# Attention-phase rework of the two-layer kernel: first-tap buffer moved into the FFN activation area, late convolution work spread over more steps, exp table warmed beforehand

A Trainium2 kernel in raw Bass, reviewed for correctness before it was run.

## The reference

~~~python
import jax, jax.numpy as jnp
from jax import lax
import numpy as np
D_MODEL = 1024
BATCH = 1
SEQ = 512
DEPTH = 2
DEC_BATCH = 8
DEC_SEQ = 16
PAST_LEN = 256
CHUNK = 64
N_HEADS = 8
HEAD_DIM = 64
ATT_W = N_HEADS * HEAD_DIM
IDX_HEADS = 4
IDX_DIM = 64
TOPK_MAX = 256
CONV_W = 512
CONV_K = 3
D_FF = 2816
Q_BLOCK = 64
ROPE_THETA = 10000.0
EPS = 1e-6
NEG = -1e30
IDX_SCALE = (IDX_DIM ** -0.5) * (IDX_HEADS ** -0.5)
IN_SIZES = (ATT_W, ATT_W, ATT_W, IDX_HEADS * IDX_DIM, IDX_DIM, IDX_HEADS, CONV_W, CONV_W, CONV_W, 2 * D_MODEL)
W_IN_COLS = sum(IN_SIZES)
kernel_name = 'dsa_shortconv_macaron_stream_step'
def rms_norm(x, g):
    xf = x.astype(jnp.float32)
    y = xf * lax.rsqrt(jnp.mean(xf * xf, axis=-1, keepdims=True) + EPS)
    return (y * g.astype(jnp.float32)).astype(x.dtype)
def half_swiglu(x, g, w_up, w_down):
    h = rms_norm(x, g)
    a, b = jnp.split(h @ w_up, 2, axis=-1)
    return x + 0.5 * ((jax.nn.silu(a) * b) @ w_down)
def rope(x, pos):
    half = x.shape[-1] // 2
    freqs = ROPE_THETA ** (-jnp.arange(half, dtype=jnp.float32) / half)
    ang = pos.astype(jnp.float32)[:, None] * freqs[None, :]
    cos = jnp.cos(ang)[:, None, :]
    sin = jnp.sin(ang)[:, None, :]
    xf = x.astype(jnp.float32)
    x1, x2 = xf[..., :half], xf[..., half:]
    return jnp.concatenate([x1 * cos - x2 * sin, x1 * sin + x2 * cos], axis=-1).astype(x.dtype)
def dsa_attend(q, qi, wi, k_all, v_all, ki_all, q_pos, k_pos, top_k):
    B = q.shape[0]
    s_idx = jnp.einsum('bthd,bsd->bths', qi, ki_all).astype(jnp.float32)
    score = jnp.einsum('bths,bth->bts', jax.nn.relu(s_idx), wi.astype(jnp.float32)) * IDX_SCALE
    q_chunk = q_pos // CHUNK
    k_chunk = k_pos // CHUNK
    adm = k_chunk[None, :] <= q_chunk[:, None]
    score = jnp.where(adm[None], score, NEG)
    _, idx = lax.top_k(score, top_k)
    valid = k_chunk[idx] <= q_chunk[None, :, None]
    bidx = jnp.arange(B)[:, None, None]
    k_sel = k_all[bidx, idx]
    v_sel = v_all[bidx, idx]
    logits = jnp.einsum('bthd,btkhd->bhtk', q, k_sel).astype(jnp.float32) * (HEAD_DIM ** -0.5)
    logits = jnp.where(valid[:, None], logits, NEG)
    p = jax.nn.softmax(logits, axis=-1).astype(v_sel.dtype)
    return jnp.einsum('bhtk,btkhd->bthd', p, v_sel)
def sparse_attention(q, qi, wi, k_all, v_all, ki_all, q_pos, k_pos, top_k):
    B, T = q.shape[0], q.shape[1]
    if T <= Q_BLOCK:
        return dsa_attend(q, qi, wi, k_all, v_all, ki_all, q_pos, k_pos, top_k)
    nb = T // Q_BLOCK
    def blk(a):
        return jnp.moveaxis(a.reshape((B, nb, Q_BLOCK) + a.shape[2:]), 1, 0)
    xs = (blk(q), blk(qi), blk(wi), q_pos.reshape(nb, Q_BLOCK))
    out = lax.map(lambda s: dsa_attend(s[0], s[1], s[2], k_all, v_all, ki_all, s[3], k_pos, top_k), xs)
    return jnp.moveaxis(out, 0, 1).reshape(B, T, N_HEADS, HEAD_DIM)
def split_cols(p):
    offs = []
    acc = 0
    for s in IN_SIZES[:-1]:
        acc += s
        offs.append(acc)
    return jnp.split(p, offs, axis=-1)
def layer(x, pos, k_past, v_past, ki_past, conv_past,
          ffn1_norm, ffn1_up, ffn1_down, mix_norm, w_in, conv_w, w_branch, w_out,
          ffn2_norm, ffn2_up, ffn2_down):
    B, T, _ = x.shape
    x = half_swiglu(x, ffn1_norm, ffn1_up, ffn1_down)
    h = rms_norm(x, mix_norm)
    q, k, v, qi, ki, wi, cb, cc, cx, gates = split_cols(h @ w_in)
    q = rope(q.reshape(B, T, N_HEADS, HEAD_DIM), pos)
    k = rope(k.reshape(B, T, N_HEADS, HEAD_DIM), pos)
    v = v.reshape(B, T, N_HEADS, HEAD_DIM)
    qi = rope(qi.reshape(B, T, IDX_HEADS, IDX_DIM), pos)
    ki = rope(ki[:, :, None, :], pos)[:, :, 0, :]
    u = cc * cx
    if k_past is None:
        k_all, v_all, ki_all = k, v, ki
        k_pos = pos
        conv_prev = jnp.zeros((B, CONV_K - 1, CONV_W), u.dtype)
    else:
        k_all = jnp.concatenate([k_past, k], axis=1)
        v_all = jnp.concatenate([v_past, v], axis=1)
        ki_all = jnp.concatenate([ki_past, ki], axis=1)
        k_pos = jnp.arange(k_all.shape[1])
        conv_prev = conv_past
    top_k = min(TOPK_MAX, k_all.shape[1] // 4)
    o_att = sparse_attention(q, qi, wi, k_all, v_all, ki_all, pos, k_pos, top_k).reshape(B, T, ATT_W)
    u_pad = jnp.concatenate([conv_prev, u], axis=1)
    y_conv = conv_w[0] * u_pad[:, 0:T]
    for j in range(1, CONV_K):
        y_conv = y_conv + conv_w[j] * u_pad[:, j:j + T]
    o_conv = cb * y_conv
    y_a = o_att @ w_branch[:ATT_W]
    y_b = o_conv @ w_branch[ATT_W:]
    g_a, g_b = jnp.split(jax.nn.sigmoid(gates), 2, axis=-1)
    x = x + (g_a * y_a + g_b * y_b) @ w_out
    x = half_swiglu(x, ffn2_norm, ffn2_up, ffn2_down)
    return x, k, v, ki, u_pad[:, -(CONV_K - 1):]
def setup_inputs(seed: int = 0) -> dict:
    key = jax.random.key(seed)
    ks = jax.random.split(key, 20)
    f = jnp.float32
    def w(k, shape, fan_in):
        return jax.random.normal(k, shape, f) * (fan_in ** -0.5)
    def gain(k, shape):
        return 1.0 + 0.01 * jax.random.normal(k, shape, f)
    return {
        'x_prompt': jax.random.normal(ks[0], (BATCH, SEQ, D_MODEL), f),
        'x_sample': jax.random.normal(ks[1], (DEC_BATCH, DEC_SEQ, D_MODEL), f),
        'cache_k': jax.random.normal(ks[2], (DEPTH, DEC_BATCH, PAST_LEN, N_HEADS, HEAD_DIM), f),
        'cache_v': jax.random.normal(ks[3], (DEPTH, DEC_BATCH, PAST_LEN, N_HEADS, HEAD_DIM), f),
        'cache_kidx': jax.random.normal(ks[4], (DEPTH, DEC_BATCH, PAST_LEN, IDX_DIM), f),
        'state_conv': jax.random.normal(ks[5], (DEPTH, DEC_BATCH, CONV_K - 1, CONV_W), f),
        'ffn1_norm': gain(ks[6], (DEPTH, D_MODEL)),
        'ffn1_up': w(ks[7], (DEPTH, D_MODEL, 2 * D_FF), D_MODEL),
        'ffn1_down': w(ks[8], (DEPTH, D_FF, D_MODEL), D_FF),
        'mix_norm': gain(ks[9], (DEPTH, D_MODEL)),
        'w_in': w(ks[10], (DEPTH, D_MODEL, W_IN_COLS), D_MODEL),
        'conv_w': w(ks[11], (DEPTH, CONV_K, CONV_W), CONV_K),
        'w_branch': w(ks[12], (DEPTH, ATT_W + CONV_W, D_MODEL), ATT_W),
        'w_out': w(ks[13], (DEPTH, D_MODEL, D_MODEL), D_MODEL),
        'ffn2_norm': gain(ks[14], (DEPTH, D_MODEL)),
        'ffn2_up': w(ks[15], (DEPTH, D_MODEL, 2 * D_FF), D_MODEL),
        'ffn2_down': w(ks[16], (DEPTH, D_FF, D_MODEL), D_FF),
        'final_norm': gain(ks[17], (D_MODEL,)),
    }
def reference(x_prompt, x_sample, cache_k, cache_v, cache_kidx, state_conv,
              ffn1_norm, ffn1_up, ffn1_down, mix_norm, w_in, conv_w, w_branch, w_out,
              ffn2_norm, ffn2_up, ffn2_down, final_norm):
    pos_p = jnp.arange(x_prompt.shape[1])
    pos_s = cache_k.shape[2] + jnp.arange(x_sample.shape[1])
    xp, xs = x_prompt, x_sample
    kp, vp, kip, cp = [], [], [], []
    kss, vss, kis, cs = [], [], [], []
    for i in range(DEPTH):
        wts = (ffn1_norm[i], ffn1_up[i], ffn1_down[i], mix_norm[i], w_in[i], conv_w[i],
               w_branch[i], w_out[i], ffn2_norm[i], ffn2_up[i], ffn2_down[i])
        xp, k1, v1, ki1, c1 = layer(xp, pos_p, None, None, None, None, *wts)
        xs, k2, v2, ki2, c2 = layer(xs, pos_s, cache_k[i], cache_v[i], cache_kidx[i], state_conv[i], *wts)
        kp.append(k1); vp.append(v1); kip.append(ki1); cp.append(c1)
        kss.append(k2); vss.append(v2); kis.append(ki2); cs.append(c2)
    y_prompt = rms_norm(xp, final_norm)
    y_sample = rms_norm(xs, final_norm)
    return (y_prompt, y_sample,
            jnp.stack(kp), jnp.stack(vp), jnp.stack(kip), jnp.stack(cp),
            jnp.stack(kss), jnp.stack(vss), jnp.stack(kis), jnp.stack(cs))
_drawn_inputs = setup_inputs
def setup_inputs(seed=0):
    import zlib
    import numpy as np
    out = dict(_drawn_inputs(seed))
    spreads = {}
    factors = {'ffn1_norm': 4.025,
     'ffn2_norm': 51.784,
     'final_norm': 188.797,
     'mix_norm': 3.648,
     'cache_k': 3.185,
     'cache_v': 4.357}
    for name, (base, spread) in spreads.items():
        noise = np.random.default_rng([zlib.crc32(name.encode()), seed]).standard_normal(out[name].shape)
        drawn = base * np.exp(spread * noise) if base else spread * noise
        out[name] = __import__('jax').numpy.asarray(drawn.astype(out[name].dtype))
    for name, factor in factors.items():
        out[name] = (out[name] * factor).astype(out[name].dtype)
    return out
~~~

## The kernel before

This version passed the check below.

Parts that the change does not touch are left out, as marked.

~~~python
from contextlib import ExitStack
import numpy as np
import concourse.bass as bass
from concourse import mybir
D_MODEL, SEQ, DEPTH, STREAMS, NEW, PAST = 1024, 512, 2, 8, 16, 256
HEADS, HD, ATT_W = 8, 64, 512
IDX_HEADS, CONV_W, D_FF = 4, 512, 2816
EPS = 1e-6
TOP_PROMPT = min(256, SEQ // 4)
TOP_STREAM = min(256, (PAST + NEW) // 4)
P = 128
T = SEQ + STREAMS * NEW
KEYS = PAST + NEW
HALF = T // 2
KB = D_MODEL // P
TT = T // P
FB = D_FF // P
GROUPS = [8, 7, 7]
AB = ATT_W // P
CB = CONV_W // P
FFN_TILES = 2 * FB + KB * len(GROUPS)
Q_AT, V_AT = 3, 3 + 2 * AB + 1
PROJ = V_AT + KB // 2 + 3 * CB
PROJ_RES = 3 + 2 * AB + 1 + 3 * CB
MIX_TILES = PROJ + 3 * KB + KB
FFN1_AT, MIX_AT, FFN2_AT = 0, FFN_TILES, FFN_TILES + MIX_TILES
GATE_AT = MIX_AT + PROJ
OUT_AT = GATE_AT + 3 * KB
TILES = 2 * FFN_TILES + MIX_TILES
MIX_RES, GATE_RES = FFN_TILES, FFN_TILES + PROJ_RES
OUT_RES, FFN2_RES = GATE_RES + 2 * KB, GATE_RES + 3 * KB
RESULTS = FFN2_RES + FFN_TILES
ALL_TILES = DEPTH * TILES
NEG = -1e30
TAKEN = -3.0e38
MASK = -float(2 ** 100)
IDX_UNITS = [(t, h) for t in (3, 2, 1) for h in range(IDX_HEADS)] + [(4, h) for h in range(IDX_HEADS)]
IDX_COLS = {1: 2 * P, 2: 3 * P, 3: 4 * P, 4: PAST + P}
SLOTS = IDX_COLS[4] + (-TOP_STREAM) % 8
ROUNDS = {1: TOP_PROMPT // 8, 2: TOP_PROMPT // 8, 3: TOP_PROMPT // 8, 4: (TOP_STREAM + 7) // 8}
NROUNDS = max(ROUNDS.values())
ATT_UNITS, ITEMS = [], []
# ... lines 43 to 48 left out
NU, NI, PAIRS = len(ATT_UNITS), len(ITEMS), HEADS // 2
ITEM_OF = [i for i, units in enumerate(ITEMS) for _ in units]
PROMPT_BEFORE = [sum(k == "prompt" for k, _, _ in ATT_UNITS[:u]) for u in range(NU)]
CONV_AT, CONV_RES = GATE_AT - 3 * CB, GATE_RES - 3 * CB
assert GATE_AT % 2 == TILES % 2 == RESULTS % 2 == MIX_AT % 2 == MIX_RES % 2 == CONV_AT % 2 == CONV_RES % 2 == 0
EARLY_CONV = 6
SPREAD_AFTER = 4
BEFORE_V = 5
LATE_CONV = 3 * CB - EARLY_CONV
PIECES = [[] for _ in range(NU + 3)]
# ... lines 59 to 61 left out
LATE_DONE = {_s: _t for _s in range(NU + 3) for _t, _c in PIECES[_s] if _c == KB - 1}
F = mybir.dt.float32
R = mybir.dt.float32r
B16 = mybir.dt.bfloat16
ALU = mybir.AluOpType
ACT = mybir.ActivationFunctionType
AX = mybir.AxisListType.X
def build(nc, wts, x_in, gains_in, cos_in, sin_in, ident_in, bmask_in, convw_in, state_in,
          kcache_in, vcache_in, kidx_in, y_out, k_out, v_out, ki_out, conv_out):
    ctx = ExitStack()
    with ctx:
# ... lines 73 to 121 left out
        wiT = at("wiT", [P, T], F, cache_at)
        scores = at("scores", [P, 9 * P], F, cache_at)
        s_scores = at("s_scores", [P, SLOTS], F, cache_at + 4 * 9 * P)
        ki_cache = at("ki_cache", [P, 4, PAST], F, cache_at + 4 * cache_words)
        qi_diag = at("qi_diag", [P, 2, P], F, cache_at + 4 * cache_words + 16 * PAST)
        assert 9 * P + SLOTS <= cache_words and 4 * PAST + 2 * P <= cache_words
        tmp, _ = new("tmp", [P, 3, T])
        prob, prob_at = new("prob", [P, 2, 4 * P])
        bmask_f = at("bmask_f", [P, P], F, prob_at)
        tap1 = at("tap1", [P, T], F, prob_at)
        prob3 = at("prob3", [P, 4 * P], F, mix_at + 10 * part)
        past = at("past", [P, CB + 1, STREAMS, 2], F, mix_at + 8 * part + 4096)
        probs = [prob[:, 0, :], prob[:, 1, :], prob3[:, :]]
        s_mask, _ = new("s_mask", [P, KEYS], B16)
        bmask, _ = new("bmask", [P, P], B16)
        ident, _ = new("ident", [P, P])
        ident_b, _ = new("ident_b", [P, P], B16)
        spread, _ = new("spread", [P, 2, HEADS, NEW], B16)
        ones, _ = new("ones", [P, 1])
# ... lines 141 to 144 left out
        tails, _ = new("tails", [P, CB, 2 + 2 * STREAMS])
        top8, _ = new("top8", [P, 4, 8])
        wi, _ = new("wi", [P, TT, IDX_HEADS])
        stats, _ = new("stats", [P, 3, TT])
        r_tok, _ = new("r_tok", [P, TT])
        neg_max, _ = new("neg_max", [P, 4])
        total, _ = new("total", [P, 4])
        inv, _ = new("inv", [P, 4])
        zero = total[:, 3:4]
        waited, _ = new("waited", [P, 4])
        lin = [ctx.enter_context(nc.psum_tensor(f"lin{i}", [P, 2, 512], F)) for i in range(2)]
        bank = ctx.enter_context(nc.psum_tensor("bank", [P, 4, 512], F))
        logit_banks = [bank[:, 0, :], bank[:, 1, :]]
        turn_banks = [bank[:, 2, :], lin[1][:, 1, :]]
        value_banks = [lin[1][:, 0, :]] + [bank[:, i, :] for i in range(4)]
        out_banks = [bank[:, 3, :], lin[1][:, 0, :]]
        def halves(ap):
            return ap.rearrange("p (a n) -> p a n", a=2)
        def res(slot):
            return lin[slot][:, :, 0:HALF]
        class Signal:
            def __init__(self, name, per_layer, ahead=0):
                self.sem = ctx.enter_context(nc.semaphore(name))
# ... lines 168 to 170 left out
        raw_in = [ctx.enter_context(nc.semaphore(f"raw_in{i}")) for i in range(2)]
        consts_in = ctx.enter_context(nc.semaphore("consts_in"))
        gains_landed = ctx.enter_context(nc.semaphore("gains_landed"))
        x_landed = [ctx.enter_context(nc.semaphore(f"x_landed{j}")) for j in range(KB)]
# ... lines 175 to 251 left out
        y_scaled = ctx.enter_context(nc.semaphore("y_scaled"))
        y_stored = ctx.enter_context(nc.semaphore("y_stored"))
        ident_in_place = ctx.enter_context(nc.semaphore("ident_in_place"))
        ones_set = ctx.enter_context(nc.semaphore("ones_set"))
        block = ctx.enter_context(nc.Block())
        NCONST = 2
# ... lines 258 to 273 left out
        def _(pool):
            def low(L, k, i=0, half=None):
                cols = slice(0, KB * P) if half is None else slice(half * KB * P // 2, (half + 1) * KB * P // 2)
                pool.wait_ge(hi_ready.sem, hi_ready.count(L, k + 1) + 2 * i)
# ... lines 278 to 288 left out
            def weigh_past(L, ct):
                st, sc, first = state[:, ct, :, :], past[:, ct, :, :], past[:, CB, :, 0:1]
                w = [convw[:, ct, i:i + 1].unsqueeze(2).to_broadcast([P, STREAMS, 2 - i]) for i in range(2)]
                if ct == 0:
                    pool.wait_ge(layer_in.sem, layer_in.count(L, 48))
                    pool.wait_ge(idx_products.sem, idx_products.count(L, len(IDX_UNITS)))
                else:
                    pool.wait_ge(conv_past.sem, conv_past.count(L, 4 * ct))
# ... lines 297 to 300 left out
            def convolve(L, ct):
                u0, u1, y = tmp[:, 1, :], tap1[:, :] if 3 * ct < EARLY_CONV else tmp[:, 0, :], tmp[:, 2, :]
                u0s, u1s, ys = [z[:, SEQ:T].rearrange("p (b t) -> p b t", t=NEW) for z in (u0, u1, y)]
                pool.wait_ge(conv_scaled.sem, conv_scaled.count(L, ct + 1))
                steps = [(y[:, 1:SEQ], u1[:, 0:SEQ - 1], 0), (ys[:, :, 1:NEW], u1s[:, :, 0:NEW - 1], 0),
                         (y[:, 2:SEQ], u0[:, 0:SEQ - 2], 1), (ys[:, :, 2:NEW], u0s[:, :, 0:NEW - 2], 2),
                         (ys[:, :, 0:2], past[:, ct, :, :], 4)]
                for out, src, after in steps:
                    if after:
                        pool.wait_ge(conv_step.sem, conv_step.count(L, 5 * ct + after))
                    if after == 4:
                        pool.wait_ge(conv_past.sem, conv_past.count(L, 4 * ct + 4))
                    nc.gpsimd.tensor_tensor(out, out, src, ALU.add).then_inc(conv_step.sem, 1)
            def gate_conv(L, ct):
                pool.wait_ge(conv_step.sem, conv_step.count(L, 5 * ct + 5))
                pool.wait_ge(evacuated.sem, evacuated.count(L, CONV_RES + 3 * ct + 3))
                nc.gpsimd.tensor_tensor(tmp[:, 2, :], tmp[:, 0, :], tmp[:, 2, :], ALU.mult).then_inc(conv_gated.sem, 1)
            with pool.Fori(0, DEPTH) as L:
                with pool.Fori(0, CONV_AT // 2) as i:
# ... lines 320 to 354 left out
        def _(pe):
            def passes(out, s, c, rhs_hi, rhs_lo, first, last):
# ... lines 357 to 361 left out
                return ins
            def linear(L, n, m, s, hi, lo, blocks=KB, before_last=None, out=None, after_block=None):
                out = res(s) if out is None else out
                pe.wait_ge(evacuated.sem, evacuated.count(L, m - 1))
# ... lines 366 to 412 left out
            def ffn(L, f, n0, m0):
                done = 0
                for nb in GROUPS:
# ... lines 416 to 424 left out
                    def last_hidden():
                        pe.wait_ge(g_ready.sem, g_ready.count(L, f * FB + done))
                    with pe.Fori(0, KB // 2) as i:
                        pe.wait_ge(g_ready.sem, g_ready.count(L, f * FB + done - 1))
                        for s in range(2):
                            linear(L, n0 + s + 2 * i, m0 + s + 2 * i, s, g_hi, g_lo, nb,
# ... lines 431 to 493 left out
            def weigh(L, item):
# ... lines 495 to 519 left out
                ins.then_inc(pv_done.sem, 1)
            def turn_rows(L, u):
                b = ATT_UNITS[u][1]
                pe.wait_ge(o_rows_out.sem, o_rows_out.count(L, b + 1))
# ... lines 524 to 526 left out
            with pe.Fori(0, DEPTH) as L:
# ... lines 528 to 530 left out
                units = iter(range(len(IDX_UNITS)))
                def proj(after_block=None):
                    nonlocal n, m
                    linear(L, n, m, n % 2, h_hi, h_lo, out=res(m % 2), after_block=after_block)
# ... lines 535 to 563 left out
                for _ in range(1 + AB):
                    proj()
                pe.wait_ge(relu_done.sem, relu_done.count(L, len(IDX_UNITS)))
                pe.wait_ge(evacuated.sem, evacuated.count(L, m - 1))
                for j in range(KB // 2):
                    value_tile(L, j)
                n, m = n + KB // 2, m + 1
                for _ in range(EARLY_CONV):
                    proj()
                pe.wait_ge(ident_in_place, 1)
                pe.wait_ge(masks_ready.sem, masks_ready.count(L, 1))
                pe.wait_ge(evacuated.sem, evacuated.count(L, m))
                for step in range(NU + 3):
                    if step < NU and step in (ITEMS[ITEM_OF[step]][0],):
                        logits(L, step)
                    def piece(tile, c):
                        n, m = CONV_AT + EARLY_CONV + tile, CONV_RES + EARLY_CONV + tile
                        if c == 0:
                            pe.wait_ge(evacuated.sem, evacuated.count(L, m))
                            pe.wait_ge(lo_ready.sem, lo_ready.count(L, n + 1))
                        ins = passes(res(0), n % 2, c, h_hi[:, c, :], h_lo[:, c, :], c == 0, c == KB - 1)
                        if c == KB - 1:
                            ins.then_inc(tile_done.sem, 1)
                    new_tile = bool(PIECES[step]) and PIECES[step][0][1] == 0
                    for tile, c in PIECES[step] if not new_tile else []:
                        piece(tile, c)
                    if 0 <= step - 2 < NU:
                        turn(L, step - 2)
                    if 0 <= step - 3 < NU and step - 3 == ITEMS[ITEM_OF[step - 3]][-1]:
                        weigh(L, ITEM_OF[step - 3])
                    for tile, c in PIECES[step] if new_tile else []:
                        piece(tile, c)
                    if step >= 4 and ATT_UNITS[step - 4][0] == "stream":
                        turn_rows(L, step - 4)
                with pe.Fori(0, KB // 2) as jj:
                    pe.wait_ge(evacuated.sem, evacuated.count(L, GATE_RES))
                    for j2 in range(2):
                        for s in range(2):
                            if s:
                                pe.wait_ge(o_kept.sem, o_kept.count(L, NI))
                            pe.wait_ge(evacuated.sem, evacuated.count(L, GATE_RES - 1 + 2 * j2 + s + 4 * jj))
                            ring = (3 * j2 + s) % 2
                            pe.wait_ge(lo_ready.sem, lo_ready.count(L, GATE_AT + 1 + 3 * j2 + s + 6 * jj))
# ... lines 607 to 630 left out
        def _(act):
            def split(L, k, i=0, step=2):
                s = k % 2
                act.wait_ge(tile_done.sem, L * TILES + (k - 1) + (step * i))
                act.wait_ge(raw_in[s], L * (8 * TILES) + 16 * (k // 2 + 1) + (8 * step) * i)
                nc.scalar.activation(w_hi[:, s, :], w_raw[:, s, :], ACT.Copy).then_inc(hi_ready.sem, 1)
            def norm_block(L, p, j):
                nc.scalar.activation(h_hi[:, j, :], x[:, j, :], ACT.Copy,
                                     scale=gain[:, j:j + 1]).then_inc(h_hi_done.sem, 1)
                if j:
                    act.wait_ge(acc_done.sem, acc_done.count(L, (p - 1) * KB + j))
# ... lines 642 to 651 left out
            def ffn(L, f, n0, m0):
                done = 0
                for g, nb in enumerate(GROUPS):
                    with act.Fori(0, nb) as i:
                        split(L, n0 + 2, i)
                        act.wait_ge(evacuated.sem, evacuated.count(L, m0 + 1 + 2 * i))
                        nc.scalar.activation(tmp[:, 1, :], tmp[:, 0, :], ACT.Silu).then_inc(silu_done.sem, 1)
                        split(L, n0 + 3, i)
                        act.wait_ge(evacuated.sem, evacuated.count(L, m0 + 2 + 2 * i))
                        nc.scalar.activation(g_hi[:, i, :], tmp[:, 2, :], ACT.Copy).then_inc(g_hi_done.sem, 1)
                    n0, m0, done = n0 + 2 * nb, m0 + 2 * nb, done + nb
                    if g < len(GROUPS) - 1:
# ... lines 664 to 669 left out
            def relu(L, u):
                n = IDX_COLS[IDX_UNITS[u][0]]
                act.wait_ge(idx_products.sem, idx_products.count(L, u + 1))
                if u >= 2:
                    act.wait_ge(idx_added.sem, idx_added.count(L, u - 1))
                nc.scalar.activation(prob[:, u % 2, 0:n], bank[:, u % 4, 0:n], ACT.Relu).then_inc(relu_done.sem, 1)
            def qi_hi(L, c):
# ... lines 677 to 694 left out
            def place_q(L, b):
# ... lines 696 to 704 left out
                nc.scalar.activation(spread[:, b % 2, :, :],
                                     ident_b[:, NEW * b:NEW * (b + 1)].unsqueeze(1).to_broadcast([P, HEADS, NEW]),
                                     ACT.Copy).then_inc(q_placed.sem, 1)
            def exps(L, u):
                p_ = probs[u % 3][:, 0:unit_columns(u)]
# ... lines 710 to 712 left out
            def take_turned(L, u):
                kind, a, h = ATT_UNITS[u]
                nb, item = blocks_of(u), ITEM_OF[u]
                src = turn_banks[u % 2][:, 0:nb * P]
                if kind == "stream":
                    if a:
                        act.wait_ge(pv_done.sem, pv_done.count(L, item - 2))
                    to = pT_s[:, 0:nb * P]
                else:
                    if item >= 4:
                        act.wait_ge(pv_done.sem, pv_done.count(L, item - 2))
                    to = pT[a][:, 0:nb, 0, h % 2, :]
                    src = src.rearrange("p (c q) -> p c q", q=P)
                act.wait_ge(turned.sem, turned.count(L, u + 1))
                nc.scalar.activation(to, src, ACT.Copy).then_inc(pT_hi.sem, 1)
            def split_kq(L, pair):
                if pair >= 2:
                    act.wait_ge(logits_done.sem, logits_done.count(L, 10 * (pair - 1)))
                nc.scalar.activation(k_hi[pair % 2][:, :], kT[:, pair, 0:SEQ], ACT.Copy)
                nc.scalar.activation(q_hi[pair % 2][:, :], qT[:, pair, 0:SEQ], ACT.Copy).then_inc(kq_hi.sem, 1)
            def split_v(L, pair):
                if pair >= 2:
                    act.wait_ge(pv_done.sem, pv_done.count(L, 6 * (pair - 1)))
                nc.scalar.activation(v_hi[pair % 2][:, :, :], v_sb[:, 0:4, pair * P:(pair + 1) * P],
                                     ACT.Copy).then_inc(v_hi_done.sem, 1)
            def take_rows(L, u):
                b = ATT_UNITS[u][1]
# ... lines 740 to 743 left out
                nc.scalar.activation(o_rows[:, :], out_banks[ITEM_OF[u] % 2][:, 0:P], ACT.Copy,
                                     scale=inv[:, 3:4]).then_inc(o_rows_out.sem, 1)
            act.dma_start(gains[:, :], gains_in).then_inc(gains_landed, 16)
            def first_split(s):
                act.wait_ge(raw_in[s], 16)
                nc.scalar.activation(w_hi[:, s, :], w_raw[:, s, :], ACT.Copy).then_inc(hi_ready.sem, 1)
            first_split(0)
            act.wait_ge(armed.sem, armed.count(0, 0))
# ... lines 752 to 757 left out
            with act.Fori(0, DEPTH) as L:
                ffn(L, 0, FFN1_AT, 0)
                act.dma_start(convw[:, :, :], convw_in[L]).then_inc(layer_in.sem, 16)
                act.dma_start(state[:, :, :, :], state_in[L]).then_inc(layer_in.sem, 16)
                act.dma_start(ki_cache[:, :, :], kidx_in[L]).then_inc(layer_in.sem, 16)
# ... lines 763 to 765 left out
                def swap_halves():
# ... lines 767 to 777 left out
                    if ki:
                        nc.scalar.activation(halves(wiT[64:64 + IDX_HEADS, :]), src[64:64 + IDX_HEADS],
                                             ACT.Copy).then_inc(swapped.sem, 1)
                    else:
                        ins.then_inc(swapped.sem, 1)
                    turns += 1
                def conv_hi(ct):
                    act.wait_ge(conv_gated.sem, conv_gated.count(L, ct + 1))
                    nc.scalar.activation(g_hi[:, AB + ct, :], tmp[:, 2, :], ACT.Copy).then_inc(o_conv_hi.sem, 1)
                def conv_result(n, m):
                    ct, what = divmod(n - CONV_AT, 3)
                    if what == 1:
                        act.wait_ge(evacuated.sem, evacuated.count(L, m + 1))
                        nc.scalar.activation(tails[:, ct, 0:2], tmp[:, 1, SEQ - 2:SEQ], ACT.Copy)
                        nc.scalar.activation(
                            tails[:, ct, 2:].rearrange("p (b t) -> p b t", t=2),
                            tmp[:, 1, SEQ:T].rearrange("p (b t) -> p b t", t=NEW)[:, :, NEW - 2:NEW],
                            ACT.Copy).then_inc(tails_kept.sem, 1)
                        if ct:
                            act.wait_ge(o_conv_lo.sem, o_conv_lo.count(L, ct))
                        act.wait_ge(tails_kept.sem, tails_kept.count(L, ct + 1))
                        early = 3 * ct < EARLY_CONV
                        if early:
                            act.wait_ge(idx_added.sem, idx_added.count(L, len(IDX_UNITS)))
                        if early and ct:
                            act.wait_ge(conv_step.sem, conv_step.count(L, 5 * ct))
                        for to, tap in ((tmp[:, 2, :], 2), (tap1[:, :] if early else tmp[:, 0, :], 1), (tmp[:, 1, :], 0)):
                            ins = nc.scalar.activation(to, tmp[:, 1, :], ACT.Copy, scale=convw[:, ct, tap:tap + 1])
                        ins.then_inc(conv_scaled.sem, 1)
                    if what == 0 and ct:
                        conv_hi(ct - 1)
                def turn_of(n):
                    if n == MIX_AT + 2:
                        qi_hi(L, 0)
                        qi_hi(L, 1)
                    if n == MIX_AT + 4:
                        act.wait_ge(roped.sem, roped.count(L, 3))
                        nc.scalar.activation(ki_hi[:, :], kiT[:, :], ACT.Copy).then_inc(idx_hi.sem, 1)
                    if n == MIX_AT + Q_AT + 2:
                        for u in range(8):
                            relu(L, u)
                    if n == MIX_AT + Q_AT + 3:
# ... lines 820 to 824 left out
                        for h in range(IDX_HEADS):
                            relu(L, 12 + h)
                            if h + 2 < IDX_HEADS:
                                place_qi(L, h + 2)
                        act.dma_start(ki_out[L], kiT[0:64, :]).then_inc(stored.sem, 16)
                for what in (["rope"] * 3 + ["half", "rope"] + ["rope"] * (2 * AB - 1) + ["v"] * (KB // 2)
                             + ["conv"] * EARLY_CONV):
                    turn_of(n)
                    if n == MIX_AT + V_AT:
                        act.wait_ge(idx_products.sem, idx_products.count(L, len(IDX_UNITS)))
                        load_cache(L, 0)
                    if n == CONV_AT + 2:
                        act.wait_ge(v_scaled.sem, v_scaled.count(L, 1))
                        act.dma_start(k_out[L], kT[:, :, :]).then_inc(stored.sem, 16)
                        act.dma_start(v_out[L], v_sb[:, :, :]).then_inc(stored.sem, 16)
                        split_kq(L, 0)
                        split_v(L, 0)
# ... lines 842 to 845 left out
                    if what == "rope":
                        swap_halves()
                    if what == "conv":
                        conv_result(n, m)
                    n += 1
                    m += {"rope": 1, "conv": 1, "half": 0, "v": 0}[what]
                    if n == MIX_AT + V_AT + KB // 2:
                        m += 1
                act.wait_ge(masks_ready.sem, masks_ready.count(L, 1))
                act.wait_ge(conv_step.sem, conv_step.count(L, 5 * (EARLY_CONV // 3)))
                load_cache(L, 1)
                for step in range(NU + 4):
                    if 0 <= step - 4 < NU and ATT_UNITS[step - 4][0] == "stream":
                        take_rows(L, step - 4)
                    if 0 <= step - 2 < NU:
                        take_turned(L, step - 2)
                    if step < NU:
                        kind, b, _ = ATT_UNITS[step]
                        exps(L, step)
                        if kind == "stream" and b + 1 < STREAMS:
                            place_q(L, b + 1)
                        if step % 10 == 3 and step // 10 + 1 < PAIRS:
                            split_kq(L, step // 10 + 1)
                        if step % 10 == 6 and step // 10 + 1 < PAIRS:
                            split_v(L, step // 10 + 1)
                    if step % 5 == 4 and step // 5 + 2 < STREAMS:
                        act.wait_ge(pv_done.sem, pv_done.count(L, 3 * (step // 5) + 1))
                        load_cache(L, step // 5 + 2)
                    for tile, c in PIECES[step] if step < NU + 3 else []:
                        if c == KB - 1:
                            split(L, CONV_AT + EARLY_CONV + tile + 2)
                            conv_result(CONV_AT + EARLY_CONV + tile, CONV_RES + EARLY_CONV + tile)
                conv_hi(CB - 1)
                act.wait_ge(tails_kept.sem, tails_kept.count(L, CB))
                act.dma_start(conv_out[L], tails[:, :, :]).then_inc(tails_stored.sem, 16)
                act.wait_ge(o_conv_lo.sem, o_conv_lo.count(L, CB))
                act.dma_start(cos_t[:, :], cos_in).then_inc(tables_in.sem, 16)
                act.wait_ge(o_kept.sem, o_kept.count(L, NI))
                act.dma_start(sin_t[:, :], sin_in).then_inc(tables_in.sem, 16)
                for c in range(AB):
                    nc.scalar.activation(g_hi[:, c, :], qT[:, c, :], ACT.Copy).then_inc(o_att_hi.sem, 1)
                with act.Fori(0, KB // 2) as jj:
                    for j2 in range(2):
                        for s in range(2):
                            split(L, GATE_AT + 3 * j2 + s + 2, jj, 6)
                            act.wait_ge(evacuated.sem, evacuated.count(L, GATE_RES + 1 + 2 * j2 + s + 4 * jj))
                            nc.scalar.activation(tmp[:, s, :], tmp[:, s, :], ACT.Sigmoid).then_inc(gate_done.sem, 1)
                        split(L, GATE_AT + 3 * j2 + 4, jj, 6)
                        act.wait_ge(mixed.sem, mixed.count(L, 3 * j2 + 3 + 6 * jj))
                        nc.scalar.activation(m_hi[:, 2 * jj + j2, :], tmp[:, 2, :], ACT.Copy).then_inc(m_hi_done.sem, 1)
                closing(L, OUT_AT, OUT_RES, 2)
                act.wait_ge(tails_stored.sem, tails_stored.count(L, 16))
# ... lines 898 to 903 left out
        def _(dve):
            def leave(L, n, m, s, out, scaled_by, factor=None):
                dve.wait_ge(tile_done.sem, tile_done.count(L, n + 1))
                if factor is None:
# ... lines 908 to 956 left out
            def ffn(L, f, n0, m0):
                done = 0
                for g, nb in enumerate(GROUPS):
                    k = f * FB + done
                    if done == 0:
                        take_r(L, (0, 2)[f])
                        dve.wait_ge(r_ready.sem, r_ready.count(L, (0, 2)[f]))
                        nc.vector.memset(waited[:, 0:1], 0.0)
                    with dve.Fori(0, nb) as i:
                        leave(L, n0 + 2 * i, m0, 0, tmp[:, 0, :], r[:, :])
                        dve.wait_ge(silu_done.sem, silu_done.count(L, k + 1 + i))
                        nc.vector.tensor_tensor(tmp[:, 1, :], tmp[:, 1, :], r[:, :], ALU.mult).then_inc(silu_scaled.sem, 1)
                        dve.wait_ge(silu_scaled.sem, silu_scaled.count(L, k + 1 + i))
                        leave(L, n0 + 1 + 2 * i, m0, 1, tmp[:, 2, :], tmp[:, 1, :])
# ... lines 971 to 990 left out
            def add_head(L, u):
# ... lines 992 to 997 left out
                else:
                    dve.wait_ge(idx_added.sem, idx_added.count(L, u))
                    ins = nc.vector.scalar_tensor_tensor(out=scores_of(t), in0=part_, scalar=weight,
                                                         in1=scores_of(t), op0=ALU.mult, op1=ALU.add)
                ins.then_inc(idx_added.sem, 1)
            def in_round(k):
                return [(t, s_scores[:, :] if t == 4 else scores_of(t)) for t in (3, 2, 1, 4) if k < ROUNDS[t]]
            def find_top(L, k):
                if k:
                    dve.wait_ge(top_taken.sem, top_taken.count(L, k))
                else:
                    dve.wait_ge(scores_ready.sem, scores_ready.count(L, 1))
                nc.vector.memset(waited[:, 0:1], 0.0)
                for t, left in in_round(k):
                    ins = nc.vector.max(top8[:, t - 1, :], left)
                ins.then_inc(top_found.sem, 1)
            def take_top(L, k):
                dve.wait_ge(top_found.sem, top_found.count(L, k + 1))
                nc.vector.memset(waited[:, 0:1], 0.0)
                for t, left in in_round(k):
                    ins = nc.vector.match_replace(left, top8[:, t - 1, :], left, TAKEN)
# ... lines 1019 to 1053 left out
            def row_max(L, u):
# ... lines 1055 to 1059 left out
                dve.wait_ge(logits_done.sem, logits_done.count(L, u + 1))
                nc.vector.memset(waited[:, 1 + u % 3:2 + u % 3], 0.0)
                nc.vector.tensor_tensor_reduce(probs[u % 3][:, 0:n], logit_banks[u % 2][:, 0:n], mask, -1.0, 3.0e38,
                                               ALU.add, ALU.min,
                                               neg_max[:, u % 3:u % 3 + 1]).then_inc(max_done.sem, 1)
            def invert(L, u):
# ... lines 1066 to 1069 left out
                dve.wait_ge(exp_done.sem, exp_done.count(L, u + 1))
                nc.vector.reciprocal(inv[:, to:to + 1], total[:, u % 3:u % 3 + 1]).then_inc(inv_done.sem, 1)
                if kind == "stream":
                    strip = strips[:, b % 2, :]
# ... lines 1074 to 1094 left out
            def pT_lo(L, u):
# ... lines 1096 to 1098 left out
                nc.vector.tensor_tensor(pT[a][:, 0:nb, 1, h % 2, :],
                                        turn_banks[u % 2][:, 0:nb * P].rearrange("p (c q) -> p c q", q=P),
                                        pT[a][:, 0:nb, 0, h % 2, :].bitcast(F), ALU.subtract).then_inc(pT_split.sem, 1)
            def lo_kq(L, pair):
                dve.wait_ge(kq_hi.sem, kq_hi.count(L, pair + 1))
                nc.vector.tensor_tensor(k_lo[:, pair, 0:SEQ], kT[:, pair, 0:SEQ], k_hi[pair % 2][:, :].bitcast(F),
# ... lines 1105 to 1115 left out
            dve.wait_ge(evacuated.sem, 2)
            nc.vector.memset(waited[:, 0:1], 0.0).then_inc(ones_set, 1)
            dve.wait_ge(ones_set, 1)
            dve.wait_ge(gains_landed, 16)
# ... lines 1120 to 1127 left out
            with dve.Fori(0, DEPTH) as L:
# ... lines 1129 to 1135 left out
                turns = 0
                def rope_next(out, factor=None, between=None):
                    nonlocal m, turns
                    rope_result(L, m, out, turns, factor, between)
# ... lines 1140 to 1180 left out
                rope_next(qT[:, 2, :], HD ** -0.5)
                dve.wait_ge(idx_added.sem, idx_added.count(L, 16))
                for t in (1, 2, 3):
                    nc.vector.memset(scores_of(t)[0:64, IDX_COLS[t] - 64:IDX_COLS[t]], NEG)
# ... lines 1185 to 1210 left out
                m += 1
                def conv_result(n, m, s):
                    ct, what = divmod(n - CONV_AT, 3)
                    if what == 0:
# ... lines 1215 to 1224 left out
                    else:
                        if 3 * ct >= EARLY_CONV:
                            dve.wait_ge(conv_step.sem, conv_step.count(L, 5 * ct + 2))
                        else:
                            dve.wait_ge(evacuated.sem, evacuated.count(L, m))
                        leave(L, n, m, s, tmp[:, 0, :], r[:, :])
                def conv_lo(ct):
                    dve.wait_ge(o_conv_hi.sem, o_conv_hi.count(L, ct + 1))
                    nc.vector.tensor_tensor(g_lo[:, AB + ct, :], tmp[:, 2, :], g_hi[:, AB + ct, :].bitcast(F),
                                            ALU.subtract).then_inc(o_conv_lo.sem, 1)
                for tile in range(EARLY_CONV):
                    if tile == EARLY_CONV - 1:
                        dve.wait_ge(stored.sem, stored.count(L, 48))
                        lo_kq(L, 0)
                    conv_result(n, m, m % 2)
                    n, m = n + 1, m + 1
                    if tile % 3 == 0 and tile:
                        conv_lo(tile // 3 - 1)
                    for _ in range(2 if (n - 1 - CONV_AT) % 3 == 0 else 1):
                        if k < NROUNDS:
                            choose_round(L, k)
                            k += 1
                    if k == NROUNDS:
                        k += 1
                        masks_from_scores(L)
                dve.wait_ge(conv_step.sem, conv_step.count(L, 5 * (EARLY_CONV // 3)))
                for step in range(NU + 4):
                    done = [tile + EARLY_CONV for tile, c in (PIECES[step] if step < NU + 3 else []) if c == KB - 1]
                    if step < NU:
                        row_max(L, step)
                    if step == 0:
                        lo_v(L, 0)
                    if 0 <= step - 1 < NU:
                        invert(L, step - 1)
                    for tile in done:
                        conv_result(CONV_AT + tile, CONV_RES + tile, 0)
                    if 0 <= step - 2 < NU and ATT_UNITS[step - 2][0] == "prompt":
                        pT_lo(L, step - 2)
                    if step % 10 == 4 and step // 10 + 1 < PAIRS:
                        lo_kq(L, step // 10 + 1)
                    if step % 10 == 7 and step // 10 + 1 < PAIRS:
                        lo_v(L, step // 10 + 1)
                    if 0 <= step - 5 < NU and ATT_UNITS[step - 5][0] == "stream":
                        keep_out(L, step - 5)
                    if 0 <= step - 4 < NU and ATT_UNITS[step - 4][0] == "prompt" and step - 4 == ITEMS[ITEM_OF[step - 4]][-1]:
                        keep_out(L, step - 4)
                    for tile in done:
                        if tile % 3 == 0:
                            conv_lo(tile // 3 - 1)
                conv_lo(CB - 1)
                for c in range(AB):
                    dve.wait_ge(o_att_hi.sem, o_att_hi.count(L, c + 1))
                    nc.vector.tensor_tensor(g_lo[:, c, :], qT[:, c, :], g_hi[:, c, :].bitcast(F),
                                            ALU.subtract).then_inc(o_att_lo.sem, 1)
                with dve.Fori(0, KB // 2) as jj:
                    for j2 in range(2):
                        for s in range(2):
                            leave(L, GATE_AT + 3 * j2 + s + 6 * jj, 0, s, tmp[:, s, :], r[:, :])
# ... lines 1283 to 1288 left out
                        dve.wait_ge(mixed.sem, mixed.count(L, 3 * j2 + 2 + 6 * jj))
                        nc.vector.tensor_tensor(tmp[:, 2, :], tmp[:, 0, :], tmp[:, 1, :], ALU.add).then_inc(mixed.sem, 1)
                        dve.wait_ge(m_hi_done.sem, m_hi_done.count(L, j2 + 1 + 2 * jj))
                        nc.vector.tensor_tensor(m_lo[:, 2 * jj + j2, :], tmp[:, 2, :],
# ... lines 1293 to 1305 left out
def kernel(x_prompt, x_sample, cache_k, cache_v, cache_kidx, state_conv, ffn1_norm, ffn1_up, ffn1_down,
# ... lines 1307 to 1368 left out
    pos = np.concatenate([np.arange(SEQ), np.tile(PAST + np.arange(NEW), STREAMS)]).astype(f32)
    angle = (pos[None, :] * freqs[:, None]).astype(f32).astype(np.float64)
    cos = np.tile(np.cos(angle), (4, 1)).astype(f32)
    sin = np.tile(np.concatenate([-np.sin(angle), np.sin(angle)]), (2, 1)).astype(f32)
# ... lines 1373 to 1394 left out
    for name, v_ in arrays.items():
        maps[name] = np.ascontiguousarray(v_)
        args.append(nc.dram_tensor(name, v_.shape, F, kind="ExternalInput").ap())
    for name, shape in outs.items():
        args.append(nc.dram_tensor(name, shape, F, kind="ExternalOutput").ap())
# ... lines 1400 to 1413 left out
~~~

## The change

The change shortens the stall between the early convolution tiles and the attention pipeline. `tap1` leaves the probability buffers for the head of `g_hi`, so the engines no longer wait for the convolution before the first logits. One guard in `take_turned` protects the overlap that remains. Late convolution work on ScalarE (weight split, first two taps, last tap) is spread over the three steps after a tile ends, and the stream rows are turned one step later so that TensorE does not wait. A one-column `Exp` on a scratch pair `warm` brings in the activation table before the first softmax.

~~~diff
--- before.py
+++ after.py
@@ -127,9 +127,9 @@
         assert 9 * P + SLOTS <= cache_words and 4 * PAST + 2 * P <= cache_words
         tmp, _ = new("tmp", [P, 3, T])
         prob, prob_at = new("prob", [P, 2, 4 * P])
         bmask_f = at("bmask_f", [P, P], F, prob_at)
-        tap1 = at("tap1", [P, T], F, prob_at)
+        tap1 = at("tap1", [P, T], F, g_hi_at)
         prob3 = at("prob3", [P, 4 * P], F, mix_at + 10 * part)
         past = at("past", [P, CB + 1, STREAMS, 2], F, mix_at + 8 * part + 4096)
         probs = [prob[:, 0, :], prob[:, 1, :], prob3[:, :]]
         s_mask, _ = new("s_mask", [P, KEYS], B16)
@@ -150,9 +150,10 @@
         neg_max, _ = new("neg_max", [P, 4])
         total, _ = new("total", [P, 4])
         inv, _ = new("inv", [P, 4])
         zero = total[:, 3:4]
-        waited, _ = new("waited", [P, 4])
+        waited, _ = new("waited", [P, 6])
+        warm = waited[:, 4:6]
         lin = [ctx.enter_context(nc.psum_tensor(f"lin{i}", [P, 2, 512], F)) for i in range(2)]
         bank = ctx.enter_context(nc.psum_tensor("bank", [P, 4, 512], F))
         logit_banks = [bank[:, 0, :], bank[:, 1, :]]
         turn_banks = [bank[:, 2, :], lin[1][:, 1, :]]
@@ -575,8 +576,10 @@
                 pe.wait_ge(evacuated.sem, evacuated.count(L, m))
                 for step in range(NU + 3):
                     if step < NU and step in (ITEMS[ITEM_OF[step]][0],):
                         logits(L, step)
+                    if 0 <= step - 5 < NU and ATT_UNITS[step - 5][0] == "stream":
+                        turn_rows(L, step - 5)
                     def piece(tile, c):
                         n, m = CONV_AT + EARLY_CONV + tile, CONV_RES + EARLY_CONV + tile
                         if c == 0:
                             pe.wait_ge(evacuated.sem, evacuated.count(L, m))
@@ -592,10 +595,8 @@
                     if 0 <= step - 3 < NU and step - 3 == ITEMS[ITEM_OF[step - 3]][-1]:
                         weigh(L, ITEM_OF[step - 3])
                     for tile, c in PIECES[step] if new_tile else []:
                         piece(tile, c)
-                    if step >= 4 and ATT_UNITS[step - 4][0] == "stream":
-                        turn_rows(L, step - 4)
                 with pe.Fori(0, KB // 2) as jj:
                     pe.wait_ge(evacuated.sem, evacuated.count(L, GATE_RES))
                     for j2 in range(2):
                         for s in range(2):
@@ -720,8 +721,10 @@
                     to = pT_s[:, 0:nb * P]
                 else:
                     if item >= 4:
                         act.wait_ge(pv_done.sem, pv_done.count(L, item - 2))
+                    elif a == 3:
+                        act.wait_ge(conv_step.sem, conv_step.count(L, 5 * (EARLY_CONV // 3)))
                     to = pT[a][:, 0:nb, 0, h % 2, :]
                     src = src.rearrange("p (c q) -> p c q", q=P)
                 act.wait_ge(turned.sem, turned.count(L, u + 1))
                 nc.scalar.activation(to, src, ACT.Copy).then_inc(pT_hi.sem, 1)
@@ -783,11 +786,13 @@
                     turns += 1
                 def conv_hi(ct):
                     act.wait_ge(conv_gated.sem, conv_gated.count(L, ct + 1))
                     nc.scalar.activation(g_hi[:, AB + ct, :], tmp[:, 2, :], ACT.Copy).then_inc(o_conv_hi.sem, 1)
-                def conv_result(n, m):
+                def conv_result(n, m, part_=None):
                     ct, what = divmod(n - CONV_AT, 3)
-                    if what == 1:
+                    early = 3 * ct < EARLY_CONV
+                    taps = ((tmp[:, 2, :], 2), (tap1[:, :] if early else tmp[:, 0, :], 1), (tmp[:, 1, :], 0))
+                    if what == 1 and part_ != 1:
                         act.wait_ge(evacuated.sem, evacuated.count(L, m + 1))
                         nc.scalar.activation(tails[:, ct, 0:2], tmp[:, 1, SEQ - 2:SEQ], ACT.Copy)
                         nc.scalar.activation(
                             tails[:, ct, 2:].rearrange("p (b t) -> p b t", t=2),
@@ -795,17 +800,17 @@
                             ACT.Copy).then_inc(tails_kept.sem, 1)
                         if ct:
                             act.wait_ge(o_conv_lo.sem, o_conv_lo.count(L, ct))
                         act.wait_ge(tails_kept.sem, tails_kept.count(L, ct + 1))
-                        early = 3 * ct < EARLY_CONV
-                        if early:
-                            act.wait_ge(idx_added.sem, idx_added.count(L, len(IDX_UNITS)))
                         if early and ct:
                             act.wait_ge(conv_step.sem, conv_step.count(L, 5 * ct))
-                        for to, tap in ((tmp[:, 2, :], 2), (tap1[:, :] if early else tmp[:, 0, :], 1), (tmp[:, 1, :], 0)):
-                            ins = nc.scalar.activation(to, tmp[:, 1, :], ACT.Copy, scale=convw[:, ct, tap:tap + 1])
-                        ins.then_inc(conv_scaled.sem, 1)
-                    if what == 0 and ct:
+                        for to, tap in taps[:2]:
+                            nc.scalar.activation(to, tmp[:, 1, :], ACT.Copy, scale=convw[:, ct, tap:tap + 1])
+                    if what == 1 and part_ != 0:
+                        to, tap = taps[2]
+                        nc.scalar.activation(to, tmp[:, 1, :], ACT.Copy,
+                                             scale=convw[:, ct, tap:tap + 1]).then_inc(conv_scaled.sem, 1)
+                    if what == 0 and ct and part_ != 1:
                         conv_hi(ct - 1)
                 def turn_of(n):
                     if n == MIX_AT + 2:
                         qi_hi(L, 0)
@@ -851,10 +856,10 @@
                     m += {"rope": 1, "conv": 1, "half": 0, "v": 0}[what]
                     if n == MIX_AT + V_AT + KB // 2:
                         m += 1
                 act.wait_ge(masks_ready.sem, masks_ready.count(L, 1))
-                act.wait_ge(conv_step.sem, conv_step.count(L, 5 * (EARLY_CONV // 3)))
                 load_cache(L, 1)
+                nc.scalar.activation(warm[:, 1:2], warm[:, 0:1], ACT.Exp)
                 for step in range(NU + 4):
                     if 0 <= step - 4 < NU and ATT_UNITS[step - 4][0] == "stream":
                         take_rows(L, step - 4)
                     if 0 <= step - 2 < NU:
@@ -870,12 +875,14 @@
                             split_v(L, step // 10 + 1)
                     if step % 5 == 4 and step // 5 + 2 < STREAMS:
                         act.wait_ge(pv_done.sem, pv_done.count(L, 3 * (step // 5) + 1))
                         load_cache(L, step // 5 + 2)
-                    for tile, c in PIECES[step] if step < NU + 3 else []:
-                        if c == KB - 1:
-                            split(L, CONV_AT + EARLY_CONV + tile + 2)
-                            conv_result(CONV_AT + EARLY_CONV + tile, CONV_RES + EARLY_CONV + tile)
+                    if step - 1 in LATE_DONE:
+                        split(L, CONV_AT + EARLY_CONV + LATE_DONE[step - 1] + 2)
+                    if step - 2 in LATE_DONE:
+                        conv_result(CONV_AT + EARLY_CONV + LATE_DONE[step - 2], CONV_RES + EARLY_CONV + LATE_DONE[step - 2], 0)
+                    if step - 3 in LATE_DONE:
+                        conv_result(CONV_AT + EARLY_CONV + LATE_DONE[step - 3], CONV_RES + EARLY_CONV + LATE_DONE[step - 3], 1)
                 conv_hi(CB - 1)
                 act.wait_ge(tails_kept.sem, tails_kept.count(L, CB))
                 act.dma_start(conv_out[L], tails[:, :, :]).then_inc(tails_stored.sem, 16)
                 act.wait_ge(o_conv_lo.sem, o_conv_lo.count(L, CB))
@@ -1232,11 +1239,8 @@
                     dve.wait_ge(o_conv_hi.sem, o_conv_hi.count(L, ct + 1))
                     nc.vector.tensor_tensor(g_lo[:, AB + ct, :], tmp[:, 2, :], g_hi[:, AB + ct, :].bitcast(F),
                                             ALU.subtract).then_inc(o_conv_lo.sem, 1)
                 for tile in range(EARLY_CONV):
-                    if tile == EARLY_CONV - 1:
-                        dve.wait_ge(stored.sem, stored.count(L, 48))
-                        lo_kq(L, 0)
                     conv_result(n, m, m % 2)
                     n, m = n + 1, m + 1
                     if tile % 3 == 0 and tile:
                         conv_lo(tile // 3 - 1)
@@ -1246,9 +1250,10 @@
                             k += 1
                     if k == NROUNDS:
                         k += 1
                         masks_from_scores(L)
-                dve.wait_ge(conv_step.sem, conv_step.count(L, 5 * (EARLY_CONV // 3)))
+                dve.wait_ge(stored.sem, stored.count(L, 48))
+                lo_kq(L, 0)
                 for step in range(NU + 4):
                     done = [tile + EARLY_CONV for tile, c in (PIECES[step] if step < NU + 3 else []) if c == KB - 1]
                     if step < NU:
                         row_max(L, step)
@@ -1267,11 +1272,10 @@
                     if 0 <= step - 5 < NU and ATT_UNITS[step - 5][0] == "stream":
                         keep_out(L, step - 5)
                     if 0 <= step - 4 < NU and ATT_UNITS[step - 4][0] == "prompt" and step - 4 == ITEMS[ITEM_OF[step - 4]][-1]:
                         keep_out(L, step - 4)
-                    for tile in done:
-                        if tile % 3 == 0:
-                            conv_lo(tile // 3 - 1)
+                    if step - 3 in LATE_DONE and LATE_DONE[step - 3] % 3 == 0:
+                        conv_lo((EARLY_CONV + LATE_DONE[step - 3]) // 3 - 1)
                 conv_lo(CB - 1)
                 for c in range(AB):
                     dve.wait_ge(o_att_hi.sem, o_att_hi.count(L, c + 1))
                     nc.vector.tensor_tensor(g_lo[:, c, :], qT[:, c, :], g_hi[:, c, :].bitcast(F),
~~~

## The check

The check is the build for the chip, then a run in the instruction-level simulator with its race detector on. The run must end, and the outputs must be finite and agree with the reference within bounds. The ways it can end:

A. it passes
B. a data race: two accesses to the same memory (SBUF, PSUM or DRAM) that nothing orders, a PSUM bank conflict among them
C. a semaphore race: a wait that different increments can meet, or an increment or clear that is not ordered with a wait and can change what the wait sees
D. deadlock or hang: instructions wait on each other for ever, whether the build finds the cycle, the simulator stops, or the run times out
E. NaN or inf turns up in an output or on the way
F. wrong values: finite, but they differ from the reference by more than the check allows
G. a read of memory that was never written or still holds another tile's data, or an access out of bounds
H. the build refuses the kernel: no space, an operand or instruction that the hardware rules do not allow, or a check of the builder such as low-precision accumulation
I. the chip stops the program with an error

## The review, before the run

**1. `warm` (least trust).** `waited` grows from four to six columns and `warm = waited[:, 4:6]`. The new instruction is `nc.scalar.activation(warm[:, 1:2], warm[:, 0:1], ACT.Exp)`.
- Its input is column 4. The visible writes to `waited` are `memset(waited[:, 0:1], 0.0)` and, in `row_max`, `memset(waited[:, 1 + u % 3:2 + u % 3], 0.0)`. Together they reach columns 0 to 3 only.
- The diff adds no memset of column 4. Only a whole-tensor memset in an omitted setup line could supply a value.
- The visible setup writes `waited[:, 0:1]` only, as a carrier for `ones_set`.
- If no such line exists, ScalarE reads never-written SBUF. The simulator holds NaN there, and exp(NaN) writes NaN into column 5 in the first layer. No output uses that value, so only a check along the way would see it.

**2. `tap1` on `g_hi_at`.**
- Writer: ScalarE in `conv_result`. Reader: Pool in `convolve`, at the first two of its five steps per channel tile.
- Reuse by the second early tile is held by `conv_step.count(L, 5 * ct)`.
- FFN1 readers of `g_hi` finished before the projections. ScalarE also waits for every index product before `load_cache(L, 0)`.
- The removed `idx_added` wait protected `prob`, which `tap1` no longer occupies.
- The next owner appears to be `pT[3]`: 4 blocks x 2 x 2 x 128 = 2048 words against 640 in `tap1`. The new wait for 5 * 2 = 10 `conv_step` increments covers it only if a == 3 first occurs in an item below 4.
- The `load_cache` waits (`3 * (step // 5) + 1`) imply groups of one stream and two prompt items. Items 1 and 2 therefore plausibly hold a = 3 and 0, but the `pT` layout and unit order are omitted. `pT_lo` reads the high half, so it should follow the same guard.

**3. Removed `conv_step` waits before the step loop.** `row_max` and `exps` write `probs`, which no longer hold `tap1`. DVE's own `add_head` reads of `prob` precede `row_max` behind its wait for 16 `idx_added`. Pool can finish the second early convolution without any attention step, so the guard makes no cycle.

**4. Late convolution.**
- `LATE_DONE` keeps one tile per step. The 48 pieces are spread over NU + 3 = 43 steps, and no two 8-piece tiles end in one step.
- Split runs at s+1, part 0 at s+2, part 1 at s+3. The last tile has `what` = 2 and needs only its split, which fits within `range(NU + 4)`.
- Part 0 reads `tmp[:, 1, :]`; part 1 scales it in place later on the same engine. `conv_scaled` is still incremented once per channel tile.
- DVE's write of `tmp[:, 0, :]` waits for `5 * ct + 2`, which needs part 1 at s1+3. The next tile ends at least three steps later, so DVE has already issued the `row_max` that ScalarE needs.
- `conv_hi` at s+2 precedes `conv_lo` at s+3; part 0 of the next tile waits for `o_conv_lo`.

**5. `turn_rows` at step-5.** With NU = 40 the last stream unit is 35, so its turn falls at step 40, inside `range(43)`. DVE's `keep_out` is in its step u+5 and TensorE turns at its step u+5 after the logits; neither needs a later step of the other. `take_rows` runs at ScalarE step u+4. Same-parity `weigh` comes two steps after the turn.

**6. `lo_kq(L, 0)` moved.** The 48 increments of `stored` come from three ScalarE DMAs issued earlier. Only logits depend on the result.

**7. Numerics and space.** Arithmetic is unchanged and `waited` grows by eight bytes per partition.

The schedule and the buffer move close on the visible lines apart from the `pT` layout. The input of the warming `Exp` does not close.

Chances: A 0.33, B 0.06, C 0.01, D 0.04, E 0.32, F 0.02, G 0.20, H 0.01, I 0.01.

The two largest entries are close. E is chosen because no visible line initialises column 4, and an unwritten column shows itself as NaN.

Forecast: E.

## The result

The version read memory that it had not written, or went out of bounds.

~~~text
RuntimeError: Attempt to read data for sbuf tensor waited_120 (id: 77) accessed memory that's uninitialized
~~~

## The repair

A later version passed the same check. Against the failing version:

~~~diff
--- before.py
+++ after.py
@@ -146,19 +146,19 @@
         top8, _ = new("top8", [P, 4, 8])
         wi, _ = new("wi", [P, TT, IDX_HEADS])
         stats, _ = new("stats", [P, 3, TT])
         r_tok, _ = new("r_tok", [P, TT])
         neg_max, _ = new("neg_max", [P, 4])
         total, _ = new("total", [P, 4])
         inv, _ = new("inv", [P, 4])
         zero = total[:, 3:4]
         waited, _ = new("waited", [P, 6])
-        warm = waited[:, 4:6]
+        warm = waited[:, 4:5]
         lin = [ctx.enter_context(nc.psum_tensor(f"lin{i}", [P, 2, 512], F)) for i in range(2)]
         bank = ctx.enter_context(nc.psum_tensor("bank", [P, 4, 512], F))
         logit_banks = [bank[:, 0, :], bank[:, 1, :]]
         turn_banks = [bank[:, 2, :], lin[1][:, 1, :]]
         value_banks = [lin[1][:, 0, :]] + [bank[:, i, :] for i in range(4)]
         out_banks = [bank[:, 3, :], lin[1][:, 0, :]]
         def halves(ap):
             return ap.rearrange("p (a n) -> p a n", a=2)
         def res(slot):
@@ -852,19 +852,19 @@
                         swap_halves()
                     if what == "conv":
                         conv_result(n, m)
                     n += 1
                     m += {"rope": 1, "conv": 1, "half": 0, "v": 0}[what]
                     if n == MIX_AT + V_AT + KB // 2:
                         m += 1
                 act.wait_ge(masks_ready.sem, masks_ready.count(L, 1))
                 load_cache(L, 1)
-                nc.scalar.activation(warm[:, 1:2], warm[:, 0:1], ACT.Exp)
+                nc.scalar.activation(warm, zero, ACT.Exp)
                 for step in range(NU + 4):
                     if 0 <= step - 4 < NU and ATT_UNITS[step - 4][0] == "stream":
                         take_rows(L, step - 4)
                     if 0 <= step - 2 < NU:
                         take_turned(L, step - 2)
                     if step < NU:
                         kind, b, _ = ATT_UNITS[step]
                         exps(L, step)
                         if kind == "stream" and b + 1 < STREAMS:
~~~

## Which parts matter

Each of these was run through the same check:

- only the part of the repair at lines 155 to 155 (from `warm = waited[:, 4:6]`) of the failing version: was refused by the build ("IndexError: slice (Some(1), Some(2), None) for dimension 1 is out of range [0, 1] for [128, 1] /   line 1404, in kernel: build(nc, *args) /   line 631, in build: @block.scalar")
- only the part of the repair at lines 861 to 861 (from `nc.scalar.activation(warm[:, 1:2], warm[:, 0:1], ACT.Exp)`) of the failing version: was refused by the build ("AssertionError: activation free size mismatch: AP[0] has 2 elements per partition, AP[1] has 1 elements per partition /   line 1404, in kernel: build(nc, *args) /   line 631, in build: @block.scalar")

## Why

**The fault.** The change widens the scratch tensor to `waited, _ = new("waited", [P, 6])` and names its last two columns with `warm = waited[:, 4:6]`. Before the attention steps, ScalarE then runs `nc.scalar.activation(warm[:, 1:2], warm[:, 0:1], ACT.Exp)`. The input is column 4 of `waited` and the output is column 5.

No printed line writes column 4. The printed writes to `waited` are memsets by VectorE. `memset(waited[:, 0:1], 0.0)` covers column 0. In `row_max`, `memset(waited[:, 1 + u % 3:2 + u % 3], 0.0)` covers columns 1, 2 and 3, since `u % 3` is 0, 1 or 2. Widening the tensor adds two columns and writes neither.

**The event.** The printed lines use `waited` only as a target of memsets, so the new activation is the only printed read of it. The activation lies inside `act.Fori(0, DEPTH)`, after the early tiles and `load_cache(L, 1)`. In the first trip ScalarE fetches column 4 there, and the simulator stops with a message that names `waited_120` and "memory that's uninitialized". The message gives neither column nor instruction. The code and the repair supply those.

The order of the engines plays no part. No wait could help, because the printed code has no producer to wait for. The second layer would meet the same thing, since the activation writes column 5 and never column 4.

**The repair.** Its second edit makes the instruction `nc.scalar.activation(warm, zero, ACT.Exp)`. The input is now `zero = total[:, 3:4]`, a column that was there before the change. Its writer is in no printed line, but the repaired version passed with this read in place. This edit removes the unwritten read. It is a cure, because the instruction no longer takes its input from memory that nothing wrote. `ACT.Exp` still runs at the same place, so the purpose of bringing in its table is kept.

The first edit makes the scratch one column, `warm = waited[:, 4:5]`, which serves only as the output. It does not supply a value. It makes the shapes agree.

**What the partial runs show.** Neither edit can stand alone as written:
- With only the narrowing, `warm[:, 1:2]` points past a one-column view, and the build refuses it with the `IndexError`.
- With only the new activation, `warm` has two columns and `zero` has one, and the build refuses it with "activation free size mismatch".

The two edits are therefore one repair in two places. Keeping the two-column view and writing `nc.scalar.activation(warm[:, 1:2], zero, ACT.Exp)` should be enough as well, and so should a memset of column 4 with a wait before the read (both not run).

**What has nothing to do with it.** The repair leaves the rest of the change alone: the move of `tap1` to `g_hi_at`, the new wait in `take_turned`, the three-step spread of the late convolution, `turn_rows` at `step - 5`, and the later `lo_kq(L, 0)`. The repaired version passes with all of these. The width of six is also untouched, and column 5 is in no printed use after the repair.

**What stays open.** The failing run stopped at this read, so it says nothing of the code after it. Only the repaired run does. Which line fills `zero` is not printed.

## On a chip

Probably no harm to the outputs: no printed line reads column 5, so the exponential of stale bytes would be dropped. The Trainium skill's page "ScalarE: Activation LUTs" says that NaN and infinite inputs yield set constants of the function, so odd bytes are not described as a fault. This rests on the printed code and that page; nothing was run on a chip.

## The review in hindsight

The review named the cause and ranked it first: its section 1 counts the memsets, finds that they reach columns 0 to 3, and says that ScalarE would read "never-written SBUF". It then chose another letter.

The step that went wrong is "The simulator holds NaN there, and exp(NaN) writes NaN into column 5". It follows the value past the read and takes for granted that the read itself is let through. The failure comes one event earlier, at the fetch of column 4. The review's next sentence, "No output uses that value, so only a check along the way would see it", already narrowed E to its words "on the way", while an unwritten operand is what G states outright.

The figures do not fit the forecast either. A stood at 0.33 and E at 0.32, so the named letter was not the largest entry. One finding seems to have been split between E (0.32) and G (0.20): the review states no ground for G other than the same missing write.

The doubt about an omitted whole-tensor memset was fair. The run settles that none had reached column 4.

The conclusions on the schedule and the buffer move agree with the repaired version, which passes with those parts unchanged; the pass does not confirm each reason given for them.

## What to carry to other kernels

When a change widens a scratch tensor and an instruction reads the new columns, list every write to the tensor by column and check that one covers the read and is ordered before it. An ordinary activation run only to warm its table, such as this `Exp`, still reads its input, and the simulator refuses an unwritten one even where the result is never used. Give such an instruction an operand that is already initialised by a write ordered before it, and match the sizes of input and output, since the build compares them.
